# A change to a kernel

A Trainium2 kernel in Tile for eight cores. Each change is traced through the code before it is run; then its result is given, and at the end why.

## The inputs

From the reference program:

~~~python
D_MODEL = 1024
BATCH = 1
SEQ = 256
DEPTH = 1
DEC_BATCH = 1
DEC_SEQ = 512
PAST_LEN = 128
D_MIX = D_MODEL
MLA_HEADS = 8
MLA_NOPE = 64
MLA_ROPE = 32
MLA_V = 64
Q_RANK = 256
KV_RANK = 128
DIFF_HEADS = 4
DIFF_HEAD_DIM = 64
DIFF_ROT = DIFF_HEAD_DIM // 4
ROPE_THETA = 500000.0
Q_BLOCK = 128
N_GROUPS = 4
EXPERTS_PER_GROUP = 8
N_EXPERTS = N_GROUPS * EXPERTS_PER_GROUP
TOP_K_IN_GROUP = 2
EXPERT_FF = 256
EPS = 1e-6
D_DIFF_QK = DIFF_HEADS * 2 * DIFF_HEAD_DIM
D_DIFF_V = DIFF_HEADS * 2 * DIFF_HEAD_DIM
SPLIT_POINTS = (Q_RANK, Q_RANK + KV_RANK, Q_RANK + KV_RANK + MLA_ROPE,
                Q_RANK + KV_RANK + MLA_ROPE + D_DIFF_QK,
                Q_RANK + KV_RANK + MLA_ROPE + 2 * D_DIFF_QK)
D_IN = Q_RANK + KV_RANK + MLA_ROPE + 2 * D_DIFF_QK + D_DIFF_V
kernel_name = "hybrid_mla_diffattn_hmoe_encoder"
~~~

The reference program's inputs, by name, type and shape, before any split over the cores:

~~~text
x_prompt: bfloat16 [1, 256, 1024]
x_sample: bfloat16 [1, 512, 1024]
attn_norm: bfloat16 [1, 1024]
w_in: bfloat16 [1, 1024, 1952]
q_norm: bfloat16 [1, 256]
w_uq: bfloat16 [1, 256, 768]
kv_norm: bfloat16 [1, 128]
w_ukv: bfloat16 [1, 128, 1024]
diff_lq1: bfloat16 [1, 64]
diff_lk1: bfloat16 [1, 64]
diff_lq2: bfloat16 [1, 64]
diff_lk2: bfloat16 [1, 64]
diff_subln: bfloat16 [1, 128]
w_out: bfloat16 [1, 1024, 1024]
ffn_norm: bfloat16 [1, 1024]
router_group: bfloat16 [1, 1024, 4]
router_group_bias: bfloat16 [1, 4]
router_expert: bfloat16 [1, 1024, 32]
router_expert_bias: bfloat16 [1, 32]
w_gate: bfloat16 [1, 32, 1024, 256]
w_up: bfloat16 [1, 32, 1024, 256]
w_down: bfloat16 [1, 32, 256, 1024]
final_norm: bfloat16 [1024]
~~~

## The kernel

This version passes the check below. Parts that the changes do not touch are left out, as marked.

~~~python
import numpy as np
import concourse.tile as tile
import concourse.bass as bass
from concourse import mybir
C8 = ("core_a", "core_b", "hbm")
BF = mybir.dt.bfloat16
F16 = mybir.dt.float16
F32 = mybir.dt.float32
F32R = mybir.dt.float32r
ACT = mybir.ActivationFunctionType
OP = mybir.AluOpType
AX = mybir.AxisListType
GROUPS = [list(range(8))]
EPS = 1e-6
SLOTS = 388
CAP = 386
I32 = mybir.dt.int32
U16 = mybir.dt.uint16
LAMBDA_INIT = 0.8 - 0.6 * float(np.exp(-0.0))
def input_shard_spec():
    return {
        "w_uq": (None, None, C8),
        "w_ukv": (None, None, C8),
    }
def _rope_tab(n, rot):
    half = rot // 2
    inv = 500000.0 ** (-np.arange(half, dtype=np.float32) / np.float32(half))
    ang = np.arange(n, dtype=np.float32)[:, None] * inv[None, :].astype(np.float32)
    c, s = np.cos(ang).astype(np.float32), np.sin(ang).astype(np.float32)
    return np.concatenate([c, c], 1), np.concatenate([-s, s], 1)
def kernel(tc, ins, outs):
    nc = tc.nc
    PE, DVE, ACTE, POOL, SP = nc.tensor, nc.vector, nc.scalar, nc.gpsimd, nc.sync
# ... lines 34 to 58 left out
    with ExitStack() as es:
# ... lines 60 to 65 left out
        def psum(tag, shape, dt=F32):
            return pp.tile(shape, dt, name=tag, tag=tag, bufs=1 if tag == "acc" else 2)
        dmy = pp.tile([128, 512], F32, name="dmy", tag="dmy", bufs=1)
        def warm(n, rhs):
            with tc.high_priority(-4000):
                for _ in range(n):
                    PE.matmul(dmy[:, 0:rhs.shape[-1]], lhsT=ones_b[:], rhs=rhs, start=True, stop=True)
        idf = cp.tile([128, 128], F32, name="idf")
        gv = cp.tile([128, 30], BF, name="gv")
# ... lines 75 to 83 left out
        wlat = wp.tile([128, 8, 416], BF, name="wlat")
        wd = wp.tile([128, 8, 256], BF, name="wdiff")
        xts = [ap.tile([128, 1024], BF, name=f"xt{i}") for i in range(6)]
        def xload(i):
            src = ins["x_prompt"][0, i * 128:(i + 1) * 128, :] if i < 2 else ins["x_sample"][0, (i - 2) * 128:(i - 1) * 128, :]
            SP.dma_start(out=xts[i][:], in_=src)
# ... lines 90 to 96 left out
        xo = ap.tile([96, 1024], BF, name="xo")
# ... lines 98 to 103 left out
        ocst = cp.tile([96, 64], F32, name="ocst")
        SP.dma_start(out=ocst[:], in_=t_ocs[bass.ds(pid * 96, 96), :])
        dcst = cp.tile([128, 6, 32], F32, name="dcst")
        SP.dma_start(out=dcst[:], in_=t_dcs[:, :].rearrange("p (i c) -> p i c", i=6))
        mcst = cp.tile([128, 2, 768], F32, name="mcst")
        SP.dma_start(out=mcst[64:96], in_=t_mcs[:, :].rearrange("p (i c) -> p i c", i=2))
        wuq = wp.tile([128, 2, 96], BF, name="wuq")
        SP.dma_start(out=wuq[:], in_=ins["w_uq"][0].rearrange("(p k) n -> p k n", k=2))
        wukv = wp.tile([128, 128], BF, name="wukv")
        SP.dma_start(out=wukv[:], in_=ins["w_ukv"][0])
        lamv = cp.tile([128, 4, 64], BF, name="lamv")
        for j, n in enumerate(["diff_lq1", "diff_lk1", "diff_lq2", "diff_lk2"]):
            SP.dma_start(out=lamv[:, j, :], in_=ins[n][0:1, :].to_broadcast([128, 64]))
        rw = wp.tile([128, 8, 36], BF, name="rw")
        SP.dma_start(out=rw[:, :, 0:4], in_=ins["router_group"][0].rearrange("(p k) n -> p k n", k=8))
        SP.dma_start(out=rw[:, :, 4:36], in_=ins["router_expert"][0].rearrange("(p k) n -> p k n", k=8))
        rb = cp.tile([96, 36], BF, name="rb")
        SP.dma_start(out=rb[:, 0:4], in_=ins["router_group_bias"][0:1, :].to_broadcast([96, 4]))
        SP.dma_start(out=rb[:, 4:36], in_=ins["router_expert_bias"][0:1, :].to_broadcast([96, 32]))
        fng = cp.tile([96, 1024], BF, name="fng")
        SP.dma_start(out=fng[:], in_=ins["final_norm"].rearrange("(o n) -> o n", o=1).to_broadcast([96, 1024]))
        wout = wp.tile([128, 8, 1024], BF, name="wout")
        for h in range(2):
            SP.dma_start(out=wout[:, 4 * (1 - h):4 * (1 - h) + 4, :], in_=ins["w_out"][0].rearrange("(k p) n -> p k n", p=128)[:, 4 * (1 - h):4 * (1 - h) + 4, :])
        wg = wp.tile([128, 4, 8, 256], BF, name="wg")
        wu = wp.tile([128, 4, 8, 256], BF, name="wu")
        wdn = wp.tile([128, 4, 2, 1024], BF, name="wdn")
        rth = cp.tile([128, 640], F16, name="rth")
        SP.dma_start(out=rth[:], in_=t_rt[:, :])
        idb = cp.tile([128, 128], BF, name="idb")
        DVE.tensor_copy(idb[:], idf[:])
        idh = cp.tile([128, 128], F16, name="idh")
        DVE.tensor_copy(idh[:], idf[:])
        ones_b = cp.tile([128, 128], BF, name="ones_b")
        POOL.memset(ones_b[:], 1.0)
        wones = cp.tile([128, 256], BF, name="wones")
        POOL.memset(wones[:], 1.0)
        wones2 = cp.tile([128, 256], BF, name="wones2")
        POOL.memset(wones2[:], 1.0)
        ones_h = cp.tile([128, 128], F16, name="ones_h")
        POOL.memset(ones_h[:], 1.0)
        ones_f = cp.tile([128, 128], F32, name="ones_f")
        POOL.memset(ones_f[:], 1.0)
        ones_r = cp.tile([128, 128], F32R, name="ones_r")
        DVE.tensor_copy(ones_r[:], ones_f[:])
        g = cp.tile([128, 28], F32, name="g")
        DVE.tensor_copy(g[:, 0:8], gv[:, 0:8])
        DVE.tensor_copy(g[:, 8:28], gv[:, 8:28])
        epst = cp.tile([128, 1], F32, name="epst")
        POOL.memset(epst[:], EPS)
        up1 = rth[:, 0:96]
        lp = cp.tile([128, 2, 64], F32, name="lp")
        DVE.tensor_tensor(lp[:], in0=lamv[:, 0::2, :], in1=lamv[:, 1::2, :], op=OP.mult)
        ls = cp.tile([128, 2], F32, name="ls")
        DVE.reduce_sum(ls[:], lp[:], axis=AX.X)
        le = cp.tile([128, 2], F32, name="le")
        ACTE.activation(le[:], ls[:], ACT.Exp)
        nlam = cp.tile([128, 1], F32, name="nlam")
        DVE.scalar_tensor_tensor(nlam[:], in0=le[:, 1:2], scalar=-LAMBDA_INIT, in1=le[:, 0:1], op0=OP.add, op1=OP.subtract)
        warm(30, wones[:])
        def rstd_of(out, ssq, n):
            np_ = out.shape[0]
            ACTE.activation(out, ssq, ACT.Ln, bias=epst[:np_, 0:1], scale=1.0 / n)
            ACTE.activation(out, out, ACT.Exp, scale=-0.5)
        junk = ap.tile([128, 1024], BF, name="junk")
        junk2 = ap.tile([128, 1024], BF, name="junk2")
        ssq = ap.tile([128, 7], F32, name="ssq")
        rst = ap.tile([128, 7], F32, name="rst")
        xoT = cp.tile([128, 8, 96], BF, name="xoT")
        def gained(xt, n, keep):
            tp = psum("st", [128, 8, n], BF)
            for k in range(8):
                PE.transpose(tp[:, k, :], xt[:n, k::8], idb[:n, :n])
            f = xp.tile([128, 8, n], F32, name="xf", tag="xf", bufs=1)
            DVE.tensor_tensor(f[:], in0=tp[:], in1=g[:, 0:8].unsqueeze(2).to_broadcast([128, 8, n]), op=OP.mult)
            ACTE.copy(keep[:], tp[:])
            hi = xp.tile([128, 8, n], BF, name="xh", tag="xh", bufs=1)
            ACTE.copy(hi[:], f[:])
            lo = xp.tile([128, 8, n], BF, name="xl", tag="xl", bufs=1)
            DVE.tensor_tensor(lo[:], in0=f[:], in1=hi[:], op=OP.subtract)
            return hi, lo
        wdh = wp.tile([128, 8, 256], BF, name="wdh")
        wdl = wp.tile([128, 8, 256], BF, name="wdl")
# ... lines 187 to 190 left out
        wdf = xp.tile([128, 2, 256], F32, name="wdf", tag="xf", bufs=1)
        POOL.tensor_tensor(wdf[:], in0=wd[:, 6:8, :], in1=g[:, 6:8].unsqueeze(2).to_broadcast([128, 2, 256]), op=OP.mult)
        POOL.tensor_tensor(wdl[:, 6:8, :], in0=wdf[:], in1=wdh[:, 6:8, :], op=OP.subtract)
        qk = ap.tile([128, 6, 128], F32, name="qk")
        vdh = ap.tile([128, 6, 128], F16, name="vdh")
        vdl = ap.tile([128, 6, 128], F16, name="vdl")
        qk4 = qk[:].rearrange("p i (c d) -> p i c d", c=2)
        r1 = ap.tile([128, 6, 2, 16], F32, name="r1")
        r2 = ap.tile([128, 6, 2, 16], F32, name="r2")
        qhl = ap.tile([128, 6, 128], F16, name="qhl")
        khh = ap.tile([128, 6, 128], F16, name="khh")
        kll = ap.tile([128, 6, 128], F16, name="kll")
        qT = ap.tile([128, 768], F16, name="qT")
        kTh = ap.tile([128, 768], F16, name="kTh")
        kTl = ap.tile([128, 768], F16, name="kTl")
        def xproj(i):
# ... lines 207 to 209 left out
            xT = xp.tile([128, 8, 128], BF, name="xT", tag="xT", bufs=3)
# ... lines 211 to 227 left out
            def tab(lo_, hi_):
                return dcst[:, s_, lo_:hi_].unsqueeze(2).to_broadcast([128, n, 2, hi_ - lo_])
# ... lines 230 to 252 left out
        c = ap.tile([96, 512], F32, name="c")
        POOL.memset(c[:, 384:512], 0.0)
        DVE.tensor_scalar(c[:, 0:384], in0=lat[:, 0:384], scalar1=rst[:96, 6:7], scalar2=None, op0=OP.mult)
        kpe = ap.tile([96, 32], F32, name="kpe")
        DVE.tensor_scalar(kpe[:], in0=lat[:, 384:416], scalar1=rst[:96, 6:7], scalar2=None, op0=OP.mult)
        csq = ap.tile([96, 2], F32, name="csq")
        ACTE.activation(junk[:96, 0:256], c[:, 0:256], ACT.Square, accum_out=csq[:, 0:1])
        ACTE.activation(junk[:96, 256:384], c[:, 256:384], ACT.Square, accum_out=csq[:, 1:2])
        crs = ap.tile([96, 2], F32, name="crs")
# ... lines 262 to 265 left out
        kt1 = ap.tile([96, 32], F32, name="kt1")
        kt2 = ap.tile([96, 32], F32, name="kt2")
# ... lines 268 to 275 left out
        ctf = ap.tile([128, 4, 96], F32, name="ctf")
        ACTE.copy(ctf[:, 3, :], ctp[:, 3, :])
        DVE.tensor_tensor(ctf[:, 0:3, :], in0=ctp[:, 0:3, :], in1=g[:, 24:27].unsqueeze(2).to_broadcast([128, 3, 96]), op=OP.mult)
        cth = ap.tile([128, 2, 4, 96], F16, name="cth")
        ACTE.copy(cth[:, 0], ctf[:])
        DVE.tensor_tensor(cth[:, 1], in0=ctf[:], in1=cth[:, 0], op=OP.subtract)
        call = ap.tile([128, 8, 2, 4, 96], F16, name="call")
        with tc.collective(replica_groups=GROUPS, shared_outs=[call[:]], sems=1) as cc:
            (recv,) = cc.sems
            inc = cc.remote_dma_broadcast_einops(call[:].rearrange("p r a b c -> p r (a b c)"), cth[:].rearrange("p a b c -> p (a b c)"), remote_sem=recv, repeat="R p f -> S p R f")
            cc.wait_inc(recv, inc, acquire=[call[:]])
        xproj(5)
        qkfinish(2, 6)
# ... lines 289 to 291 left out
        REG = [(0, 256), (256, 512)]
        def attention(nm, s_pairs, v_parts, scale, dst):
            for (c0, n) in ((256, 512), (0, 256)):
                i0, nt = c0 // 128, n // 128
                ops = psum("acc", [128, n])
                for q in range(nt):
# ... lines 298 to 301 left out
                    mx = xp.tile([128, 4], F32, name="mx" + nm, tag="mx", bufs=3)
                    DVE.tensor_reduce(mx[:, 0:1], sp[:], axis=AX.X, op=OP.max, negate=True)
                    DVE.tensor_scalar(mx[:, 1:2], in0=mx[:, 0:1], scalar1=scale, scalar2=None, op0=OP.mult)
                    P = xp.tile([128, 512], F16, name="P" + nm, tag="P", bufs=3)
                    ACTE.activation(P[:, 0:n], sp[:], ACT.Exp, bias=mx[:, 1:2], scale=scale, accum_out=mx[:, 2:3])
                    DVE.reciprocal(mx[:, 3:4], mx[:, 2:3])
                    DVE.tensor_scalar(P[:, 0:n], in0=P[:, 0:n], scalar1=mx[:, 3:4], scalar2=None, op0=OP.mult)
                    warm(4, P[:, 0:256])
                    tp = psum("st", [128, nt, 128], F16)
                    for kt in range(nt):
                        PE.transpose(tp[:, kt, :], P[:, kt * 128:kt * 128 + 128], idh[:])
                    PT = xp.tile([128, 4, 128], F16, name="PT" + nm, tag="PT", bufs=3)
                    (ACTE.copy if q % 2 == 0 else DVE.tensor_copy)(PT[:, 0:nt, :], tp[:])
                    for kt in range(nt):
                        for j, v in enumerate(v_parts):
                            PE.matmul(ops[:, q * 128:(q + 1) * 128], lhsT=v[:, i0 + kt, :], rhs=PT[:, kt, :], start=(kt == 0 and j == 0), stop=(kt == nt - 1 and j == len(v_parts) - 1))
                f0, f1 = (0, 32) if c0 == 0 else (32, 96)
                ACTE.copy(dst[:, :, f0:f1], ops[:].rearrange("p (s f) -> p s f", s=8))
        def gated(dma, after):
            tc.add_manual_dep(dma.ins, after.ins.name, mybir.DependencyInfo(mybir.DependencyClass.Sync, mybir.DependencyReason.DATA), reason="load after exchange")
        def alltoall(dst, src):
            with tc.collective(replica_groups=GROUPS, shared_outs=[dst[:]], sems=1) as cc:
                (recv,) = cc.sems
                inc = cc.remote_dma_broadcast_einops(dst[:], src[:], remote_sem=recv, rearrange="R p S f -> S p R f")
                cc.wait_inc(recv, inc, acquire=[dst[:]])
        ALL = slice(0, 128)
        od = ap.tile([128, 8, 96], F32, name="od")
        attention("d", [(qT, kTh, ALL), (qT, kTl, ALL)], [vdh, vdl], 0.125, od)
        ed = cp.tile([128, 8, 96], F32, name="ed")
        alltoall(ed, od)
        wrot = wp.tile([128, 2, 32], BF, name="wrot")
        DVE.tensor_scalar(wrot[:, :, 0:16], in0=wuq[:, :, 80:96], scalar1=-1.0, scalar2=None, op0=OP.mult)
        DVE.tensor_copy(wrot[:, :, 16:32], wuq[:, :, 64:80])
        wv2 = wp.tile([128, 128], BF, name="wv2")
        DVE.tensor_copy(wv2[:, 0:64], wukv[:, 64:128])
        DVE.tensor_copy(wv2[:, 64:128], wukv[:, 64:128])
        qmh = ap.tile([96, 768], F16, name="qmh")
        qml = ap.tile([96, 768], F16, name="qml")
        kmh = ap.tile([96, 768], F16, name="kmh")
        kml = ap.tile([96, 768], F16, name="kml")
        qmf = ap.tile([96, 768], F32, name="qmf")
        qt1 = ap.tile([96, 512], F32, name="qt1")
        vmh = ap.tile([128, 6, 128], F16, name="vmh")
        vml = ap.tile([128, 6, 128], F16, name="vml")
        def cat(c0):
            return (0, 32) if c0 == 0 else (32, 96)
        call_seen = None
        for (c0, n) in REG[::-1]:
            f0, f1 = cat(c0)
            qp = psum("tp", [96, n])
            qr = psum("tp", [96, n])
            kp = psum("tp", [64, n])
            for j in range(2):
                for hl in range(2):
                    PE.matmul(qp[:], lhsT=wuq[:, j, :], rhs=call[:, :, hl, j, f0:f1], start=(j == 0 and hl == 0), stop=(j == 1 and hl == 1))
            for j in range(2):
                for hl in range(2):
                    PE.matmul(qr[64:96, :], lhsT=wrot[:, j, :], rhs=call[:, :, hl, j, f0:f1], start=(j == 0 and hl == 0), stop=(j == 1 and hl == 1))
            for hl in range(2):
                PE.matmul(kp[:], lhsT=wukv[:, 0:64], rhs=call[:, :, hl, 2, f0:f1], start=(hl == 0), stop=(hl == 1))
            cs = slice(c0, c0 + n)
            DVE.tensor_tensor(qmf[64:96, cs], in0=qp[64:96, :], in1=mcst[64:96, 0, cs], op=OP.mult)
            DVE.tensor_tensor(qt1[64:96, 0:n], in0=qr[64:96, :], in1=mcst[64:96, 1, cs], op=OP.mult)
            ACTE.copy(qmf[0:64, cs], qp[0:64, :])
            DVE.tensor_tensor(qmf[64:96, cs], in0=qmf[64:96, cs], in1=qt1[64:96, 0:n], op=OP.add)
            DVE.tensor_copy(qmh[:, cs], qmf[:, cs])
            POOL.tensor_tensor(qml[:, cs], in0=qmf[:, cs], in1=qmh[:, cs], op=OP.subtract)
            ACTE.copy(kmh[0:64, cs], kp[:])
            DVE.tensor_tensor(kml[0:64, cs], in0=kp[:], in1=kmh[0:64, cs], op=OP.subtract)
            for hl, dstk in enumerate((kmh, kml)):
                krope = POOL.tensor_copy(dstk[64:96, cs].rearrange("p (s f) -> p s f", s=8), call[64:96, :, hl, 3, f0:f1])
                if call_seen is None:
                    call_seen = krope
                    for e in (1, 0, 2, 3):
                        gated(SP.dma_start(out=wg[:, e], in_=ins["w_gate"][0, bass.ds(pid + 8 * e, 1)].rearrange("o (p k) n -> p (o k) n", k=8)), krope)
                        gated(SP.dma_start(out=wu[:, e], in_=ins["w_up"][0, bass.ds(pid + 8 * e, 1)].rearrange("o (p k) n -> p (o k) n", k=8)), krope)
        ckn = ap.tile([128, 2, 768], F16, name="ckn")
        for hl in range(2):
            for (c0, n) in REG:
                f0, f1 = cat(c0)
                DVE.tensor_copy(ckn[:, hl, c0:c0 + n].rearrange("p (s f) -> p s f", s=8), call[:, :, hl, 2, f0:f1])
        for (i0, i1) in ((2, 6), (0, 2)):
            vp = psum("tp", [128, i1 - i0, 128])
            for i in range(i0, i1):
                for hl in range(2):
                    PE.matmul(vp[:, i - i0, :], lhsT=ckn[:, hl, 128 * i:128 * i + 128], rhs=wv2[:], start=(hl == 0), stop=(hl == 1))
            ACTE.copy(vmh[:, i0:i1, :], vp[:])
            DVE.tensor_tensor(vml[:, i0:i1, :], in0=vp[:], in1=vmh[:, i0:i1, :], op=OP.subtract)
        om = ap.tile([128, 8, 96], F32, name="om")
        K96 = slice(0, 96)
        attention("m", [(qmh, kmh, K96), (qml, kmh, K96), (qmh, kml, K96)], [vmh, vml], float(96 ** -0.5), om)
        mxh = cp.tile([128, 8, 96], F16, name="mxh")
        mxl = cp.tile([128, 8, 96], F16, name="mxl")
        of = cp.tile([128, 4, 96], F32, name="of")
        dseen = DVE.scalar_tensor_tensor(of[:], in0=ed[:, 1::2, :], scalar=nlam[:, 0:1], in1=ed[:, 0::2, :], op0=OP.mult, op1=OP.add)
        for e in (1, 0, 2, 3):
            gated(SP.dma_start(out=wdn[:, e], in_=ins["w_down"][0, bass.ds(pid + 8 * e, 1)].rearrange("o (p k) n -> p (o k) n", k=2)), dseen)
        osq = cp.tile([128, 4, 96], F32R, name="osq")
        DVE.tensor_tensor(osq[:], in0=of[:], in1=of[:], op=OP.mult)
        oms = psum("mm", [128, 4 * 96])
        PE.matmul(oms[:], lhsT=ones_r[:], rhs=osq[:].rearrange("p h f -> p (h f)"), start=True, stop=True)
        ors = cp.tile([128, 4, 96], F32, name="ors")
        rstd_of(ors[:].rearrange("p h f -> p (h f)"), oms[:], 128)
        DVE.tensor_tensor(of[:], in0=of[:], in1=ors[:], op=OP.mult)
        sgl = cp.tile([128, 1], F32, name="sgl")
        DVE.tensor_scalar(sgl[:], in0=g[:, 27:28], scalar1=1.0 - LAMBDA_INIT, scalar2=None, op0=OP.mult)
        DVE.tensor_scalar(of[:], in0=of[:], scalar1=sgl[:, 0:1], scalar2=None, op0=OP.mult)
        ACTE.copy(mxh[:, 4:8, :], of[:])
        DVE.tensor_tensor(mxl[:, 4:8, :], in0=of[:], in1=mxh[:, 4:8, :], op=OP.subtract)
        po = [psum("tp", [128, 4, 96]) for _ in range(2)]
        def outproj(mh, kts):
            for m in range(4):
                mm = mh * 4 + m
                for t in (mxh, mxl):
                    for kt in kts:
                        PE.matmul(po[mh][:, m, :], lhsT=wout[:, kt, mm::8], rhs=t[:, kt, :], start=(m == 0 and kt == 4 and t is mxh), stop=(m == 3 and kt == 3 and t is mxl))
        outproj(0, [4, 5, 6, 7])
        outproj(1, [4, 5, 6, 7])
        em = cp.tile([128, 8, 96], F32, name="em")
        alltoall(em, om)
        es1.close()
        ap = es.enter_context(tc.sbuf_pool(name="act2", bufs=1, reuse_waits="tile"))
        for par in range(2):
            rows = slice(64 * par, 64 * par + 64)
            (ACTE.copy if par else DVE.tensor_copy)(mxh[rows, 0:4, :], em[rows, par::2, :])
        for par in range(2):
            rows = slice(64 * par, 64 * par + 64)
            DVE.tensor_tensor(mxl[rows, 0:4, :], in0=em[rows, par::2, :], in1=mxh[rows, 0:4, :], op=OP.subtract)
        x2 = ap.tile([128, 8, 96], F32, name="x2")
        t32 = ap.tile([128, 8, 96], F32, name="t32")
        thi = ap.tile([128, 8, 96], BF, name="thi")
        tlo = ap.tile([128, 8, 96], BF, name="tlo")
        xsq = ap.tile([128, 8, 96], F32R, name="xsq")
        lg = psum("mm", [96, 36])
        sb_ = psum("st", [128, 96])
        sc_ = psum("mm", [96, 2])
        tall = [ap.tile([128, 8, 96, 4], BF, name=f"tall{h}", tag=f"tall{h}") for h in range(2)]
        gl = ap.tile([96, 8, 4], F32, name="gl")
        gbc = ap.tile([128, 8, 96], BF, name="gbc")
        x1 = ExitStack()
        cc = x1.enter_context(tc.collective(replica_groups=GROUPS, shared_outs=[tall[0][:], tall[1][:], gl[:], gbc[:]], sems=4))
        outproj(0, [0, 1, 2, 3])
        outproj(1, [0, 1, 2, 3])
        for h in range(2):
            hs = slice(4 * h, 4 * h + 4)
            DVE.tensor_tensor(x2[:, hs, :], in0=po[h][:], in1=xoT[:, hs, :], op=OP.add)
            ACTE.activation(xsq[:, hs, :], x2[:, hs, :], ACT.Square)
            DVE.tensor_tensor(t32[:, hs, :], in0=x2[:, hs, :], in1=g[:, 8 + 4 * h:12 + 4 * h].unsqueeze(2).to_broadcast([128, 4, 96]), op=OP.mult)
            for k in range(4 * h, 4 * h + 4):
                PE.matmul(sc_[:], lhsT=xsq[:, k, :], rhs=ones_r[:, 0:2], start=(k == 0), stop=(k == 7))
            ACTE.copy(thi[:, hs, :], t32[:, hs, :])
            DVE.tensor_tensor(tlo[:, hs, :], in0=t32[:, hs, :], in1=thi[:, hs, :], op=OP.subtract)
            for t in (thi, tlo):
                for k in range(4 * h, 4 * h + 4):
                    PE.matmul(lg[:], lhsT=t[:, k, :], rhs=rw[:, k, :], start=(k == 0 and t is thi), stop=(k == 7 and t is tlo))
            for k in range(4 * h, 4 * h + 4):
                PE.matmul(sb_[:], lhsT=ones_r[:], rhs=xsq[:, k, :], start=(k == 0), stop=(k == 7))
        rsc = ap.tile([96, 1], F32, name="rsc")
        rstd_of(rsc[:], sc_[:, 0:1], 1024)
        rsb = ap.tile([128, 96], F32, name="rsb")
        rstd_of(rsb[:], sb_[:], 1024)
        def send(c_, sem, out, in_, **kw):
            assert c_.remote_dma_broadcast_einops(out, in_, remote_sem=sem, **kw) == 16
        lgs = ap.tile([96, 36], F32, name="lgs")
        DVE.scalar_tensor_tensor(lgs[:], in0=lg[:], scalar=rsc[:, 0:1], in1=rb[:], op0=OP.mult, op1=OP.add)
        ngm = ap.tile([96, 1], F32, name="ngm")
        DVE.tensor_reduce(ngm[:], lgs[:, 0:4], axis=AX.X, op=OP.max, negate=True)
        ge = ap.tile([96, 4], F32, name="ge")
        gs = ap.tile([96, 1], F32, name="gs")
        ACTE.activation(ge[:], lgs[:, 0:4], ACT.Exp, bias=ngm[:, 0:1], accum_out=gs[:])
        goh = ap.tile([96, 4], F32, name="goh")
        DVE.tensor_scalar(goh[:], in0=lgs[:, 0:4], scalar1=ngm[:, 0:1], scalar2=0.0, op0=OP.add, op1=OP.is_ge)
        wsel = ap.tile([96, 8, 4], F32, name="wsel")
        el_v = lgs[:, 4:36].rearrange("p (g e) -> p e g", g=4)
        DVE.tensor_tensor(wsel[:], in0=el_v, in1=goh[:].unsqueeze(1).to_broadcast([96, 8, 4]), op=OP.mult)
        wl = ap.tile([96, 8], F32, name="wl")
        DVE.reduce_sum(wl[:], wsel[:], axis=AX.X)
        w8 = ap.tile([96, 8], F32, name="w8")
        DVE.max(w8[:], wl[:])
        nw = ap.tile([96, 1], F32, name="nw")
        DVE.tensor_scalar(nw[:], in0=w8[:, 0:1], scalar1=-1.0, scalar2=None, op0=OP.mult)
        we = ap.tile([96, 8], F32, name="we")
        ACTE.activation(we[:], wl[:], ACT.Exp, bias=nw[:, 0:1])
        wm = ap.tile([96, 8], F32, name="wm")
        ws = ap.tile([96, 1], F32, name="ws")
        DVE.scalar_tensor_tensor(wm[:], in0=wl[:], scalar=w8[:, 1:2], in1=we[:], op0=OP.is_ge, op1=OP.mult, accum_out=ws[:])
        den = ap.tile([96, 1], F32, name="den")
        DVE.tensor_tensor(den[:], in0=ws[:], in1=gs[:], op=OP.mult)
        rden = ap.tile([96, 1], F32, name="rden")
        DVE.reciprocal(rden[:], den[:])
        gates = ap.tile([96, 8, 4], F32, name="gates")
        DVE.scalar_tensor_tensor(gates[:], in0=wm[:].unsqueeze(2).to_broadcast([96, 8, 4]), scalar=rden[:, 0:1], in1=goh[:].unsqueeze(1).to_broadcast([96, 8, 4]), op0=OP.mult, op1=OP.mult)
        send(cc, cc.sems[0], gl[:], gates[:], rearrange="R p S f -> S p R f")
        for h in range(2):
            tb = ap.tile([128, 96, 4], BF, name=f"tb{h}")
            DVE.tensor_tensor(tb[:].rearrange("p t k -> p k t"), in0=t32[:, 4 * h:4 * h + 4, :], in1=rsb[:].unsqueeze(1).to_broadcast([128, 4, 96]), op=OP.mult)
            send(cc, cc.sems[1 + h], tall[h][:].rearrange("p r a b -> p r (a b)"), tb[:].rearrange("p a b -> p (a b)"), repeat="R p f -> S p R f")
        cc.wait_inc(cc.sems[0], 16, acquire=[gl[:]])
        wmb = ap.tile([96, 8], BF, name="wmb")
        DVE.tensor_scalar(wmb[:], in0=wm[:], scalar1=rden[:, 0:1], scalar2=None, op0=OP.mult)
        gps = ap.tile([128, 8, 96], BF, name="gps")
        for h in range(2):
            gp = psum("tp", [128, 4, 96])
            for c_ in range(4):
                PE.matmul(gp[:, c_, :], lhsT=wmb[:, 4 * h + c_:4 * h + c_ + 1].to_broadcast([96, 128]), rhs=idb[:96, :96], start=True, stop=True)
            ACTE.copy(gps[:, 4 * h:4 * h + 4, :], gp[:])
        send(cc, cc.sems[3], gbc[:], gps[:], rearrange="R p S f -> S p R f")
        cc.wait_inc(cc.sems[1], 16, acquire=[tall[0][:]])
        cc.wait_inc(cc.sems[2], 16, acquire=[tall[1][:]])
        cc.wait_inc(cc.sems[3], 16, acquire=[gbc[:]])
        x1.close()
        BIG = 16384.0
        M = ap.tile([96, 4, 8], F16, name="M")
        DVE.tensor_scalar(M[:], in0=gl[:].rearrange("p r g -> p g r"), scalar1=0.0, scalar2=None, op0=OP.is_gt)
        Mf = M[:].rearrange("p g r -> p (g r)")
        Mi = ap.tile([96, 32], F16, name="Mi")
        DVE.tensor_tensor_scan(Mi[:], ones_h[:96, 0:32], Mf, 0.0, op0=OP.mult, op1=OP.add)
        qp_ = psum("mm", [96, 32])
        PE.matmul(qp_[:], lhsT=up1[:96, :], rhs=Mf, start=True, stop=False)
        PE.matmul(qp_[:], lhsT=ones_h[:96, :96], rhs=Mi[:], start=False, stop=True)
        cum = psum("st", [96, 4])
        PE.matmul(cum[:], lhsT=ones_h[:96, :96], rhs=Mi[:, 7::8], start=True, stop=True)
        NY = 2 * SLOTS + 1
        ys = [ap.tile([128, NY, 2], BF, name=f"ys{q}") for q in range(4)]
        for q in range(4):
            POOL.memset(ys[q][:, SLOTS:NY, :], 0.0)
        jidx = ap.tile([128, 48], U16, name="jidx")
        slz0 = ap.tile([96, 8], F32, name="slz0")
        def book(base, xg, gs_, nm):
            cl = ap.tile([96, 4], F32, name="cl" + nm, tag="clr")
            DVE.tensor_scalar(cl[:], in0=cum[:], scalar1=float(-base), scalar2=0.0, op0=OP.add, op1=OP.max)
            DVE.tensor_scalar(cl[:], in0=cl[:], scalar1=float(CAP), scalar2=None, op0=OP.min)
            sR = ap.tile([96, 1], F32, name="sR" + nm, tag="sRr")
            DVE.tensor_scalar(sR[:], in0=cl[:, 3:4], scalar1=-1.0, scalar2=float(SLOTS - 1 - base) - BIG, op0=OP.mult, op1=OP.add)
            MA = ap.tile([96, 4, 8], F32, name="MA" + nm, tag="MAr")
            q3 = qp_[:].rearrange("p (g r) -> p g r", g=4)
            if base == 0:
                DVE.scalar_tensor_tensor(MA[:], in0=q3, scalar=float(CAP), in1=M[:], op0=OP.is_lt, op1=OP.mult)
            else:
                DVE.scalar_tensor_tensor(MA[:], in0=q3, scalar=float(base), in1=M[:], op0=OP.is_ge, op1=OP.mult)
            qs = ap.tile([96, 4, 8], F32, name="qs" + nm, tag="qsr")
            DVE.scalar_tensor_tensor(qs[:, 0:2, :], in0=q3[:, 0:2, :], scalar=float(1 - base) - BIG, in1=MA[:, 0:2, :], op0=OP.add, op1=OP.mult)
            DVE.scalar_tensor_tensor(qs[:, 2:4, :], in0=q3[:, 2:4, :], scalar=sR[:, 0:1], in1=MA[:, 2:4, :], op0=OP.add, op1=OP.mult)
            sl = ap.tile([96, 8], F32, name="sl" + nm, tag="slr")
            DVE.reduce_sum(sl[:], qs[:].rearrange("p g r -> p r g"), axis=AX.X)
            sli = ap.tile([96, 8], I32, name="sli" + nm, tag="slir")
            DVE.tensor_scalar(sli[:], in0=sl[:], scalar1=BIG, scalar2=None, op0=OP.add)
            lo = ap.tile([96, 8], I32, name="lo" + nm, tag="lor")
            DVE.tensor_scalar(lo[:], in0=sli[:], scalar1=15, scalar2=None, op0=OP.bitwise_and)
            hi = ap.tile([96, 8], I32, name="hi" + nm, tag="hir")
            DVE.tensor_scalar(hi[:], in0=sli[:], scalar1=4, scalar2=None, op0=OP.arith_shift_right)
            A = ap.tile([96, 8, 16], F16, name="A" + nm, tag="Ar")
            DVE.tensor_tensor(A[:], in0=rth[:96, 96:112].unsqueeze(1).to_broadcast([96, 8, 16]), in1=lo[:].unsqueeze(2).to_broadcast([96, 8, 16]), op=OP.is_equal)
            A2 = ap.tile([96, 8, 16], F16, name="A2" + nm, tag="A2r")
            DVE.tensor_tensor(A2[:], in0=A[:], in1=rth[:96, 224:352].rearrange("p (r c) -> p r c", r=8), op=OP.mult)
            B = ap.tile([96, 8, 25], F16, name="B" + nm, tag="Br")
            DVE.tensor_tensor(B[:], in0=rth[:96, 424:449].unsqueeze(1).to_broadcast([96, 8, 25]), in1=hi[:].unsqueeze(2).to_broadcast([96, 8, 25]), op=OP.is_equal)
            ip0 = psum("mm", [16, 25])
            for r in range(8):
                PE.matmul(ip0[:], lhsT=A2[:, r, :], rhs=B[:, r, :], start=(r == 0), stop=(r == 7))
            i16 = ap.tile([16, 25], F16, name="i16" + nm, tag="i16r")
            DVE.tensor_copy(i16[:], ip0[:])
            ip = psum("mm", [128, 25])
            PE.matmul(ip[:], lhsT=rth[:16, 449:577], rhs=i16[:], start=True, stop=True)
            i4 = ap.tile([128, 25], U16, name="i4" + nm, tag="i4r")
            DVE.tensor_scalar(i4[:], in0=ip[:], scalar1=2.0, scalar2=None, op0=OP.mult)
            i1 = ap.tile([128, 25], U16, name="i1" + nm, tag="i1r")
            DVE.tensor_copy(i1[:], ip[:])
            if base == 0:
                ACTE.copy(wones2[:, 0:25], ip[:])
                warm(14, wones2[:])
            for h in range(2):
                POOL.indirect_copy(xg[h].bitcast(F32)[:, 0:389, :], tall[h][:].rearrange("p r t k -> p (r t) k").bitcast(F32), i4[:, 0:25], True)
            POOL.indirect_copy(gs_[:, 0:390], gbc[:].rearrange("p r t -> p (r t)"), i1[:, 0:25], True)
            wd4 = ap.tile([96, 4], F32, name="wd4" + nm, tag="wd4r")
            DVE.tensor_scalar(wd4[:, 0:2], in0=cl[:, 0:2], scalar1=1.0, scalar2=None, op0=OP.add)
            DVE.tensor_scalar(wd4[:, 2:4], in0=cl[:, 1:3], scalar1=cl[:, 3:4], scalar2=-1.0, op0=OP.subtract, op1=OP.mult)
            wi = ap.tile([1, 4], I32, name="wi" + nm)
            DVE.tensor_copy(wi[:, 0:2], wd4[0:1, 0:2])
            DVE.tensor_scalar(wi[:, 2:4], in0=wd4[0:1, 2:4], scalar1=1.0, scalar2=None, op0=OP.add)
            slz = slz0 if base == 0 else ap.tile([96, 8], F32, name="slzb")
            DVE.tensor_scalar(slz[:], in0=sl[:], scalar1=BIG, scalar2=float(SLOTS), op0=OP.add, op1=OP.min)
            if base:
                sm1 = ap.tile([96, 8], F32, name="sm1")
                DVE.tensor_scalar(sm1[:], in0=slz[:], scalar1=1.0, scalar2=None, op0=OP.add)
                DVE.scalar_tensor_tensor(sm1[:], in0=slz[:], scalar=float(SLOTS), in1=sm1[:], op0=OP.is_lt, op1=OP.mult)
                DVE.tensor_tensor(slz[:], in0=slz0[:], in1=sm1[:], op=OP.add)
            C6 = ap.tile([96, 8, 6], F16, name="C6" + nm, tag="C6r")
            DVE.tensor_tensor(C6[:], in0=slz[:].unsqueeze(2).to_broadcast([96, 8, 6]), in1=rth[:96, 577:583].unsqueeze(1).to_broadcast([96, 8, 6]), op=OP.mult)
            jp = psum("tp", [128, 48])
            PE.matmul(jp[:], lhsT=rth[:96, 449:577], rhs=C6[:].rearrange("p r c -> p (r c)"), start=True, stop=True)
            DVE.tensor_copy(jidx[:], jp[:])
            return wi
        def fwd(t, j):
            return t[:, 0:SLOTS] if j < 2 else t[:, SLOTS - 1::-1]
        def experts(xg, gs_, wi, c0, nm, done):
            sr = []
            for j in range(4):
                n = PE.value_load(wi[0:1, j:j + 1], min_val=1, max_val=SLOTS - 1)
                sgn = 1 if j < 2 else -1
                a8, a1 = PE.shape_register(2 * j), PE.shape_register(2 * j + 1)
                PE.move_shape([a8, a1], [[(4 * sgn, n)], [(sgn, n)]])
                sr.append((a8, a1))
            hh = ap.tile([128, 2, SLOTS], BF, name="hh" + nm, tag="hhr")
            pg = [psum("mm", [128, SLOTS]) for _ in range(2)]
            pu = [psum("st", [128, SLOTS]) for _ in range(2)]
            for t in (*pg, *pu):
                ACTE.copy(t[:], zer[:])
            def gu(w_, p_, fh, e, k, start, stop):
                PE.matmul(fwd(p_, e).shape_from_register(sr[e][1]), lhsT=w_[:, e, k, fh::2], rhs=fwd(xg[k // 4][:, :, k % 4], e).shape_from_register(sr[e][0]), start=start, stop=stop)
            for fh in range(2):
                for w_, p_ in ((wg, pg[fh]), (wu, pu[fh])):
                    for e in (1, 2):
                        for k in range(4):
                            gu(w_, p_, fh, e, k, k == 0 and e == 1, False)
            for fh in range(2):
                for w_, p_ in ((wg, pg[fh]), (wu, pu[fh])):
                    for e in (1, 2):
                        for k in range(4, 8):
                            gu(w_, p_, fh, e, k, False, k == 7 and e == 2)
                    for e in (0, 3):
                        for k in range(8):
                            gu(w_, p_, fh, e, k, k == 0 and e == 0, k == 7 and e == 3)
                sg = ap.tile([128, SLOTS], BF, name="sg" + nm, tag="sg", bufs=2)
                silu = ACTE.activation(sg[:], pg[fh][:], ACT.Silu)
                if fh == 1 and c0 == 0:
                    pre = ACTE.preload_act_table_set("natural_log_exp_and_others")
                    gated(pre, silu)
                sg2 = ap.tile([128, SLOTS], BF, name="sg2" + nm, tag="sg2", bufs=2)
                DVE.tensor_tensor(sg2[:], in0=sg[:], in1=gs_[:, 0:SLOTS], op=OP.mult)
                DVE.tensor_tensor(hh[:, fh, :], in0=sg2[:], in1=pu[fh][:], op=OP.mult)
            TAGS = ["tp", "acc", "tp", "mm", "st", "mm", "st", "tp"]
            for q in range(4):
                for m2 in range(2):
                    m = 2 * q + m2
                    py = psum(TAGS[m], [128, SLOTS])
                    if m % 2:
                        DVE.memset(py[:], 0.0)
                    else:
                        ACTE.copy(py[:], zer[:])
                    for e in (1, 2, 0, 3):
                        for fh in range(2):
                            PE.matmul(fwd(py, e).shape_from_register(sr[e][1]), lhsT=wdn[:, e, fh, m::8], rhs=fwd(hh[:, fh, :], e).shape_from_register(sr[e][1]), start=(fh == 0 and e in (1, 0)), stop=(fh == 1 and e in (2, 3)))
                    (ACTE.copy if m % 2 else DVE.tensor_copy)(ys[q][:, c0:c0 + SLOTS, m2], py[:])
                done(q)
        zer = ap.tile([128, SLOTS], BF, name="zer")
        POOL.memset(zer[:], 0.0)
        toti = ap.tile([1, 1], I32, name="toti")
        DVE.tensor_copy(toti[:], cum[0:1, 3:4])
        xga = [ap.tile([128, 400, 4], BF, name=f"xg{h}a", tag=f"xga{h}") for h in range(2)]
        gsa = ap.tile([128, 400], BF, name="gsa")
        wia = book(0, [t[:] for t in xga], gsa, "a")
        x2t = ap.tile([96, 8, 128], F32, name="x2t")
        for h in range(2):
            xt_ = psum("tp", [96, 4, 128])
            for k in range(4):
                PE.transpose(xt_[:, k, :], x2[:, 4 * h + k, :], idf[:])
            ACTE.copy(x2t[:, 4 * h:4 * h + 4, :], xt_[:])
        total = nc.values_load(toti[0:1, 0:1], min_val=0, max_val=768)
        with tc.If(total > CAP):
            xb = ap.tile([128, 8, 1024], BF, name="xb", tag="fin_")
# ... lines 663 to 665 left out
            wib = book(CAP, xgb, gsb, "b")
            experts(xgb, gsb, wib, SLOTS + 1, "b", lambda q: None)
        ydt = [ap.tile([128, 400, 4], BF, name=f"yd{q}", tag=f"xga{q}") if q < 2 else ap.tile([128, 400, 4], BF, name=f"yd{q}") for q in range(4)]
        yd = [t[:].rearrange("p s k -> p (s k)")[:, 0:1536].rearrange("p (r t m) -> p r t m", r=8, m=2) for t in ydt]
        yr = [ap.tile([128, 8, 96, 4], BF, name=f"yr{h}", tag=f"tall{h}") for h in range(2)]
        yrq = [yr[q // 2][:].rearrange("p r t m -> p (r t m)")[:, 1536 * (q % 2):1536 * (q % 2) + 1536].rearrange("p (r t m) -> p r t m", r=8, m=2) for q in range(4)]
        fin_ = ap.tile([128, 8, 1024], BF, name="fin", tag="fin_")
        fin = fin_[:96]
        x3x = ExitStack()
        cc = x3x.enter_context(tc.collective(replica_groups=GROUPS, shared_outs=[yr[0][:], yr[1][:], fin], sems=5))
        def back(q):
            POOL.indirect_copy(yd[q].rearrange("p r t m -> p (r t) m").bitcast(F32), ys[q][:].bitcast(F32), jidx[:, 0:48], True)
            send(cc, cc.sems[q], yrq[q].rearrange("p r t m -> p r (t m)"), yd[q].rearrange("p r t m -> p r (t m)"), rearrange="R p S f -> S p R f")
        experts([t[:] for t in xga], gsa, wia, 0, "a", back)
        warm(12, yd[3][:, 0:2].rearrange("p r t m -> p (r t m)")[:, 0:256])
        x3 = ap.tile([96, 8, 128], F32, name="x3")
        sq = ap.tile([96, 2, 128], BF, name="sq")
        fs = ap.tile([96, 6], F32, name="fs")
        yt = ap.tile([96, 128, 8], BF, name="yt")
        fngv = fng[:].rearrange("t (p k) -> t k p", k=8)
        for q in range(4):
            cc.wait_inc(cc.sems[q], 16, acquire=[yrq[q]])
            pz = psum("mm", [96, 2, 128])
            for m in range(2):
                for r in range(8):
                    PE.matmul(pz[:, m, :], lhsT=yrq[q][:, r, :, m], rhs=idb[:], start=(r == 0), stop=(r == 7))
            hs = slice(2 * q, 2 * q + 2)
            DVE.tensor_tensor(x3[:, hs, :], in0=pz[:], in1=x2t[:, hs, :], op=OP.add)
            ACTE.activation(sq[:], x3[:, hs, :], ACT.Square, accum_out=fs[:, q:q + 1])
            DVE.tensor_tensor(x3[:, hs, :], in0=x3[:, hs, :], in1=fngv[:, hs, :], op=OP.mult)
        DVE.reduce_sum(fs[:, 4:5], fs[:, 0:4], axis=AX.X)
        rstd_of(fs[:, 5:6], fs[:, 4:5], 1024)
        ytv = yt[:].rearrange("t p k -> t k p")
        ACTE.activation(ytv[:, 0:4, :], x3[:, 0:4, :], ACT.Copy, scale=fs[:, 5:6])
        DVE.tensor_scalar(ytv[:, 4:8, :], in0=x3[:, 4:8, :], scalar1=fs[:, 5:6], scalar2=None, op0=OP.mult)
        send(cc, cc.sems[4], fin, yt[:].rearrange("p q k -> p (q k)"), repeat="R p f -> S p R f")
        cc.wait_inc(cc.sems[4], 16, acquire=[fin])
        x3x.close()
        SP.dma_start(out=outs[0][0].rearrange("(r p) d -> p r d", p=32), in_=fin[0:32])
        SP.dma_start(out=outs[1][0].rearrange("(r p) d -> p r d", p=64), in_=fin[32:96])
~~~

## The check

Each version is built for the chip and then run in the instruction-level simulator with its race detector on. The run must end, and the outputs must be finite and agree with the reference within bounds. A version can fail by a data race, a semaphore race, a deadlock, NaN or inf, wrong values, a read of memory that it has not written, or a refusal by the build. The simulator fills memory that was never written with NaN and refuses most reads of bytes that still belong to an earlier tile. Tile gives a tile its slot at its first write; tiles of one tag take their slots in the order in which the code first writes them, while other ready work may be reordered; a deadlock over slots is found when the kernel is built.

## Change 1, to the kernel above

~~~diff
--- before.py
+++ after.py
@@ -462,6 +462,12 @@
         rstd_of(rsb[:], sb_[:], 1024)
         def send(c_, sem, out, in_, **kw):
             assert c_.remote_dma_broadcast_einops(out, in_, remote_sem=sem, **kw) == 16
+        tsend = []
+        for h in range(2):
+            tb = ap.tile([128, 96, 4], BF, name=f"tb{h}")
+            POOL.tensor_tensor(tb[:].rearrange("p t k -> p k t"), in0=t32[:, 4 * h:4 * h + 4, :], in1=rsb[:].unsqueeze(1).to_broadcast([128, 4, 96]), op=OP.mult)
+            tsend.append((tall[h][:].rearrange("p r a b -> p r (a b)"), tb[:].rearrange("p a b -> p (a b)")))
+        send(cc, cc.sems[1], *tsend[0], repeat="R p f -> S p R f")
         lgs = ap.tile([96, 36], F32, name="lgs")
         DVE.scalar_tensor_tensor(lgs[:], in0=lg[:], scalar=rsc[:, 0:1], in1=rb[:], op0=OP.mult, op1=OP.add)
         ngm = ap.tile([96, 1], F32, name="ngm")
@@ -492,10 +498,7 @@
         gates = ap.tile([96, 8, 4], F32, name="gates")
         DVE.scalar_tensor_tensor(gates[:], in0=wm[:].unsqueeze(2).to_broadcast([96, 8, 4]), scalar=rden[:, 0:1], in1=goh[:].unsqueeze(1).to_broadcast([96, 8, 4]), op0=OP.mult, op1=OP.mult)
         send(cc, cc.sems[0], gl[:], gates[:], rearrange="R p S f -> S p R f")
-        for h in range(2):
-            tb = ap.tile([128, 96, 4], BF, name=f"tb{h}")
-            DVE.tensor_tensor(tb[:].rearrange("p t k -> p k t"), in0=t32[:, 4 * h:4 * h + 4, :], in1=rsb[:].unsqueeze(1).to_broadcast([128, 4, 96]), op=OP.mult)
-            send(cc, cc.sems[1 + h], tall[h][:].rearrange("p r a b -> p r (a b)"), tb[:].rearrange("p a b -> p (a b)"), repeat="R p f -> S p R f")
+        send(cc, cc.sems[2], *tsend[1], repeat="R p f -> S p R f")
         cc.wait_inc(cc.sems[0], 16, acquire=[gl[:]])
         wmb = ap.tile([96, 8], BF, name="wmb")
         DVE.tensor_scalar(wmb[:], in0=wm[:], scalar1=rden[:, 0:1], scalar2=None, op0=OP.mult)
@@ -505,6 +508,13 @@
             for c_ in range(4):
                 PE.matmul(gp[:, c_, :], lhsT=wmb[:, 4 * h + c_:4 * h + c_ + 1].to_broadcast([96, 128]), rhs=idb[:96, :96], start=True, stop=True)
             ACTE.copy(gps[:, 4 * h:4 * h + 4, :], gp[:])
+        x2t = ap.tile([96, 8, 128], F32, name="x2t")
+        for h in range(2):
+            xt_ = psum("tp", [96, 4, 128])
+            for k in range(4):
+                PE.transpose(xt_[:, k, :], x2[:, 4 * h + k, :], idf[:])
+            x2c = ACTE.copy(x2t[:, 4 * h:4 * h + 4, :], xt_[:])
+        gated(ACTE.preload_act_table_set("silu_and_others"), x2c)
         send(cc, cc.sems[3], gbc[:], gps[:], rearrange="R p S f -> S p R f")
         cc.wait_inc(cc.sems[1], 16, acquire=[tall[0][:]])
         cc.wait_inc(cc.sems[2], 16, acquire=[tall[1][:]])
@@ -569,7 +579,7 @@
             DVE.tensor_copy(i1[:], ip[:])
             if base == 0:
                 ACTE.copy(wones2[:, 0:25], ip[:])
-                warm(14, wones2[:])
+                warm(5, wones2[:])
             for h in range(2):
                 POOL.indirect_copy(xg[h].bitcast(F32)[:, 0:389, :], tall[h][:].rearrange("p r t k -> p (r t) k").bitcast(F32), i4[:, 0:25], True)
             POOL.indirect_copy(gs_[:, 0:390], gbc[:].rearrange("p r t -> p (r t)"), i1[:, 0:25], True)
@@ -605,45 +615,44 @@
             hh = ap.tile([128, 2, SLOTS], BF, name="hh" + nm, tag="hhr")
             pg = [psum("mm", [128, SLOTS]) for _ in range(2)]
             pu = [psum("st", [128, SLOTS]) for _ in range(2)]
-            for t in (*pg, *pu):
-                ACTE.copy(t[:], zer[:])
+            for t in (*pu, *pg):
+                DVE.memset(t[:], 0.0)
             def gu(w_, p_, fh, e, k, start, stop):
                 PE.matmul(fwd(p_, e).shape_from_register(sr[e][1]), lhsT=w_[:, e, k, fh::2], rhs=fwd(xg[k // 4][:, :, k % 4], e).shape_from_register(sr[e][0]), start=start, stop=stop)
             for fh in range(2):
-                for w_, p_ in ((wg, pg[fh]), (wu, pu[fh])):
+                for w_, p_ in ((wu, pu[fh]), (wg, pg[fh])):
                     for e in (1, 2):
                         for k in range(4):
                             gu(w_, p_, fh, e, k, k == 0 and e == 1, False)
             for fh in range(2):
-                for w_, p_ in ((wg, pg[fh]), (wu, pu[fh])):
+                for w_, p_ in ((wu, pu[fh]), (wg, pg[fh])):
                     for e in (1, 2):
                         for k in range(4, 8):
                             gu(w_, p_, fh, e, k, False, k == 7 and e == 2)
                     for e in (0, 3):
                         for k in range(8):
                             gu(w_, p_, fh, e, k, k == 0 and e == 0, k == 7 and e == 3)
+                ug = ap.tile([128, SLOTS], BF, name="ug" + nm, tag="sg2", bufs=2)
+                DVE.tensor_tensor(ug[:], in0=pu[fh][:], in1=gs_[:, 0:SLOTS], op=OP.mult)
                 sg = ap.tile([128, SLOTS], BF, name="sg" + nm, tag="sg", bufs=2)
-                silu = ACTE.activation(sg[:], pg[fh][:], ACT.Silu)
-                if fh == 1 and c0 == 0:
-                    pre = ACTE.preload_act_table_set("natural_log_exp_and_others")
-                    gated(pre, silu)
-                sg2 = ap.tile([128, SLOTS], BF, name="sg2" + nm, tag="sg2", bufs=2)
-                DVE.tensor_tensor(sg2[:], in0=sg[:], in1=gs_[:, 0:SLOTS], op=OP.mult)
-                DVE.tensor_tensor(hh[:, fh, :], in0=sg2[:], in1=pu[fh][:], op=OP.mult)
+                ACTE.activation(sg[:], pg[fh][:], ACT.Silu)
+                DVE.tensor_tensor(hh[:, fh, :], in0=sg[:], in1=ug[:], op=OP.mult)
             TAGS = ["tp", "acc", "tp", "mm", "st", "mm", "st", "tp"]
             for q in range(4):
                 for m2 in range(2):
                     m = 2 * q + m2
                     py = psum(TAGS[m], [128, SLOTS])
-                    if m % 2:
+                    if m in (5, 6):
+                        ACTE.copy(py[:], zer[:])
+                    else:
                         DVE.memset(py[:], 0.0)
-                    else:
-                        ACTE.copy(py[:], zer[:])
                     for e in (1, 2, 0, 3):
                         for fh in range(2):
                             PE.matmul(fwd(py, e).shape_from_register(sr[e][1]), lhsT=wdn[:, e, fh, m::8], rhs=fwd(hh[:, fh, :], e).shape_from_register(sr[e][1]), start=(fh == 0 and e in (1, 0)), stop=(fh == 1 and e in (2, 3)))
-                    (ACTE.copy if m % 2 else DVE.tensor_copy)(ys[q][:, c0:c0 + SLOTS, m2], py[:])
+                    cp_ = (ACTE.copy if m % 2 else DVE.tensor_copy)(ys[q][:, c0:c0 + SLOTS, m2], py[:])
                 done(q)
+            if c0 == 0:
+                gated(ACTE.preload_act_table_set("natural_log_exp_and_others"), cp_)
         zer = ap.tile([128, SLOTS], BF, name="zer")
         POOL.memset(zer[:], 0.0)
         toti = ap.tile([1, 1], I32, name="toti")
@@ -651,12 +660,6 @@
         xga = [ap.tile([128, 400, 4], BF, name=f"xg{h}a", tag=f"xga{h}") for h in range(2)]
         gsa = ap.tile([128, 400], BF, name="gsa")
         wia = book(0, [t[:] for t in xga], gsa, "a")
-        x2t = ap.tile([96, 8, 128], F32, name="x2t")
-        for h in range(2):
-            xt_ = psum("tp", [96, 4, 128])
-            for k in range(4):
-                PE.transpose(xt_[:, k, :], x2[:, 4 * h + k, :], idf[:])
-            ACTE.copy(x2t[:, 4 * h:4 * h + 4, :], xt_[:])
         total = nc.values_load(toti[0:1, 0:1], min_val=0, max_val=768)
         with tc.If(total > CAP):
             xb = ap.tile([128, 8, 1024], BF, name="xb", tag="fin_")
@@ -677,7 +680,7 @@
             POOL.indirect_copy(yd[q].rearrange("p r t m -> p (r t) m").bitcast(F32), ys[q][:].bitcast(F32), jidx[:, 0:48], True)
             send(cc, cc.sems[q], yrq[q].rearrange("p r t m -> p r (t m)"), yd[q].rearrange("p r t m -> p r (t m)"), rearrange="R p S f -> S p R f")
         experts([t[:] for t in xga], gsa, wia, 0, "a", back)
-        warm(12, yd[3][:, 0:2].rearrange("p r t m -> p (r t m)")[:, 0:256])
+        warm(12, yd[1][:, 0:2].rearrange("p r t m -> p (r t m)")[:, 0:256])
         x3 = ap.tile([96, 8, 128], F32, name="x3")
         sq = ap.tile([96, 2, 128], BF, name="sq")
         fs = ap.tile([96, 6], F32, name="fs")
@@ -692,12 +695,15 @@
             hs = slice(2 * q, 2 * q + 2)
             DVE.tensor_tensor(x3[:, hs, :], in0=pz[:], in1=x2t[:, hs, :], op=OP.add)
             ACTE.activation(sq[:], x3[:, hs, :], ACT.Square, accum_out=fs[:, q:q + 1])
+            if q == 2:
+                DVE.reduce_sum(fs[:, 4:5], fs[:, 0:3], axis=AX.X)
+                DVE.tensor_scalar(fs[:, 4:5], in0=fs[:, 4:5], scalar1=1.0 / 1024, scalar2=EPS, op0=OP.mult, op1=OP.add)
             DVE.tensor_tensor(x3[:, hs, :], in0=x3[:, hs, :], in1=fngv[:, hs, :], op=OP.mult)
-        DVE.reduce_sum(fs[:, 4:5], fs[:, 0:4], axis=AX.X)
-        rstd_of(fs[:, 5:6], fs[:, 4:5], 1024)
+        ACTE.activation(fs[:, 5:6], fs[:, 3:4], ACT.Ln, bias=fs[:, 4:5], scale=1.0 / 1024)
+        ACTE.activation(fs[:, 5:6], fs[:, 5:6], ACT.Exp, scale=-0.5)
         ytv = yt[:].rearrange("t p k -> t k p")
-        ACTE.activation(ytv[:, 0:4, :], x3[:, 0:4, :], ACT.Copy, scale=fs[:, 5:6])
-        DVE.tensor_scalar(ytv[:, 4:8, :], in0=x3[:, 4:8, :], scalar1=fs[:, 5:6], scalar2=None, op0=OP.mult)
+        ACTE.activation(ytv[:, 0:3, :], x3[:, 0:3, :], ACT.Copy, scale=fs[:, 5:6])
+        DVE.tensor_scalar(ytv[:, 3:8, :], in0=x3[:, 3:8, :], scalar1=fs[:, 5:6], scalar2=None, op0=OP.mult)
         send(cc, cc.sems[4], fin, yt[:].rearrange("p q k -> p (q k)"), repeat="R p f -> S p R f")
         cc.wait_inc(cc.sems[4], 16, acquire=[fin])
         x3x.close()
~~~

### Trace

1. Hunks in order.
   - a: `tb` for both halves moves from DVE to POOL and ahead of the router. The send on `cc.sems[1]` goes first.
   - b: the old loop becomes a single send on `cc.sems[2]`.
   - c: the `x2t` transposes (tag "tp") move up before the `gbc` send, and a `silu_and_others` preload is added.
   - d: `warm` goes from 14 to 5.
   - e: in `experts`, DVE zeroes `pu` and `pg`, up runs before gate, `ug` takes tag "sg2", the zeroing engines of `py` change, and the log/exp preload moves to the end.
   - f: the old `x2t` block goes.
   - g: the last `warm` reads `yd[1]`.
   - h: the final norm folds columns 0 to 2 of `fs` early, and the split of `yt` becomes 3/5.

2. Is the POOL `tb` legal? `POOL.tensor_tensor(tb[:].rearrange("p t k -> p k t"), in0=t32[...], in1=rsb[:]...)` has two F32 inputs and a BF output, all `ap` tiles in SBUF, so the Trainium skill's bar on GpSimd touching PSUM (page "PSUM — Partial Sum Buffer") is not met. Shapes are [128,4,96] on all three. `rsb` is written by `rstd_of(rsb[:], sb_[:], 1024)`, printed just above. `t32` is written per half in the earlier loop: half 0 reads k 0..3 and half 1 reads 4..7. All bytes have writers.

3. Do the two `tb` tiles share a slot, so that the deferred send of half 1 reads other bytes? The names are `tb0` and `tb1`, and no tag merges them; in the old loop they were named the same way. `tsend[1]` keeps an AP of `tb1`, which nothing writes again. `send(cc, cc.sems[1], *tsend[0], repeat=...)` unpacks to `out, in_` in the order of the signature. Closed.

4. Semaphores of the first exchange. The sends use sems 1, 0, 2, 3, each once, with the assertion of 16. The waits are `wait_inc(cc.sems[0], 16, acquire=[gl[:]])`, then 1, 2 and 3 with `tall[0]`, `tall[1]` and `gbc`. Every wait keeps its own single increment source, and every core issues the same order. Could the early send on sem 1 block the gate send? Its source `tb0` depends on `rsb` and `t32` and on nothing received in this collective. No circle arises. `tall` is in `shared_outs` of the collective, which is entered before `outproj(0, [0, 1, 2, 3])`, so the target is covered as before.

5. Slots of "tp" (two). The order of first writes is now `po[0]`, `po[1]`, `gp` h=0, `gp` h=1, `xt_` h=0, `xt_` h=1, then `jp`. `po` is last read by the `x2` additions, and `gp` by `ACTE.copy(gps...)`. `xt_` h=0 takes the bank of `gp` h=0 after that copy, and is freed by the copy into `x2t`. `jp` then follows. None of these consumers waits on a later "tp" tile, so there is no cycle. Each `xt_` is [96,4,128] F32, 2048 bytes, one bank. The transpose has `x2` [128,96] as input and `idf` as identity, output [96,128]; the lines themselves are unchanged.

6. Does `x2t` read finished data? `x2` is written by DVE for both halves before the router, and is not rewritten. `x2t` is next read by the final addition `in1=x2t[:, hs, :]`. Closed by the single declaration left after hunk f.

7. The new preload: could Exp or Ln run under the silu set? `gated(ACTE.preload_act_table_set("silu_and_others"), x2c)` puts it after the second `x2t` copy. By tag order that copy follows both `gp` tiles, which need `wmb`, hence `wm`, hence `we`'s Exp. `ge` feeds `gs`, then `den` and `rden`, which `wmb` also needs, so that Exp is earlier too; so is the Ln/Exp of `rsc`, which feeds `lgs`. Only the Ln/Exp of `rsb` is not on that chain. Would that break values? The Trainium skill (page "ScalarE: Activation LUTs") says a compiler pass puts a load before every activation that needs one, so a late one would cost a reload. Is the set name known to the builder? The skill's list of sets is partial and does not name it; this stays a small residual risk of a refusal. `gated` uses `.ins`, which the passing code already used on a preload.

8. The accumulators in `experts`. `for t in (*pu, *pg): DVE.memset(t[:], 0.0)` writes F32 PSUM from VectorE, a 4-byte dtype, allowed. Within tag "mm" the order is still `pg[0]`, `pg[1]`, and within "st" `pu[0]`, `pu[1]`. Four tiles live in four banks. For `pu[0]`: e=1, k=0 has start, e=1 k=1..3 and e=2 k=0..3 add, later k=4..7, then e=0, k=0 starts again. Swapping the pairs changes the order between banks only, so no start flag clears another tile's bits.

9. `ug`: `in0=pu[fh][:]` is PSUM and `in1=gs_[:, 0:SLOTS]` SBUF, one PSUM input, legal. All 388 columns of `pu` are zeroed first, and `gs_` has 390 columns filled. Tag "sg2" has two slots of the same [128,388] BF shape as before; trips fh=0 and fh=1 take one each, and each is freed by its `hh` product. Does the product hold? silu(pg)·(pu·gate) equals the old (silu·gate)·pu, with one bf16 rounding in another place of equal size.

10. `py`: m=0,1,2,3,4,7 are memset by DVE, and 5 and 6 copied from `zer`, so each of the eight is zeroed once. `zer` is written by POOL before either call. `cp_` after the loop is m=7, an ACT copy; the preload hangs on it and only for c0==0. It waits on nothing later. Silu inside the branch for c0=389 keeps the silu set.

11. `warm(12, yd[1][:, 0:2]...)`: 2·96·2 = 384 columns, of which 256 are read. `back(1)` fills 768 pairs, 1536 elements, of that tile through `jidx[:, 0:48]` (48·16 = 768). Read beside a send that also only reads. Written before reading; `dmy` has its own bank.

12. The final norm. At q=2, `fs[:, 0:3]` holds the sums of q=0,1,2, each from `accum_out=fs[:, q:q + 1]`. Column 4 becomes S/1024 + EPS. After q=3, Ln of `fs[:, 3:4]`/1024 plus bias `fs[:, 4:5]` gives ln(total/1024 + EPS), then Exp with -0.5. That is algebraically the old rstd, with EPS counted once. Is column 4 rewritten or column 3 read early? The Ln stands after the loop and reads column 3, so Tile's tracking orders it behind the q=3 Square. The DVE reduce-then-scale pair on column 4 is likewise tracked.

13. `ytv[:, 0:3]` by ACT and `3:8` by DVE cover 8 of 8, and both read `x3` after the fng product. `fs[:, 5:6]` is written first.

14. Weighing: no step ended in a fault. The riskiest new access is the early send of `tb0` into `tall[0]`, closed by its own semaphore, `cc.wait_inc(cc.sems[1], 16, acquire=[tall[0][:]])`. What remains is the unlisted set name and the builder's handling of an extra preload inside the collective. The forecast is a pass.

Verdict before the run: it passes the check (chance of passing: 86 in 100).

### Result

The version passed the check.

## Why change 1 passed

A near version read memory that it had not written, or went out of bounds:

~~~text
concourse.bass_interp.WorkerFailure: Worker process crashed during simulation: 1 (exit code 1), 2 (exit code 1), 3 (exit code 1), 4 (exit code 1), 5 (exit code 1), 6 (exit code 1), 7 (exit code 1), 8 (exit code 1)
Worker 1 raised RuntimeError: Attempt to read data for psum tensor st_1878 (id: 91) accessed memory that's potentially conflicting with
- st_445 (line 67, id: 10)
- st_998 (line 67, id: 53)
~~~

From that version to this one:

~~~diff
--- before.py
+++ after.py
@@ -616,4 +616,6 @@
             pg = [psum("mm", [128, SLOTS]) for _ in range(2)]
             pu = [psum("st", [128, SLOTS]) for _ in range(2)]
+            for t in (*pu, *pg):
+                DVE.memset(t[:], 0.0)
             def gu(w_, p_, fh, e, k, start, stop):
                 PE.matmul(fwd(p_, e).shape_from_register(sr[e][1]), lhsT=w_[:, e, k, fh::2], rhs=fwd(xg[k // 4][:, :, k % 4], e).shape_from_register(sr[e][0]), start=start, stop=stop)
@@ -641,12 +643,17 @@
                     m = 2 * q + m2
                     py = psum(TAGS[m], [128, SLOTS])
+                    if m in (5, 6):
+                        ACTE.copy(py[:], zer[:])
+                    else:
+                        DVE.memset(py[:], 0.0)
                     for e in (1, 2, 0, 3):
                         for fh in range(2):
                             PE.matmul(fwd(py, e).shape_from_register(sr[e][1]), lhsT=wdn[:, e, fh, m::8], rhs=fwd(hh[:, fh, :], e).shape_from_register(sr[e][1]), start=(fh == 0 and e in (1, 0)), stop=(fh == 1 and e in (2, 3)))
                     cp_ = (ACTE.copy if m % 2 else DVE.tensor_copy)(ys[q][:, c0:c0 + SLOTS, m2], py[:])
+                done(q)
             if c0 == 0:
                 gated(ACTE.preload_act_table_set("natural_log_exp_and_others"), cp_)
-            for q in range(4):
-                done(q)
+        zer = ap.tile([128, SLOTS], BF, name="zer")
+        POOL.memset(zer[:], 0.0)
         toti = ap.tile([1, 1], I32, name="toti")
         DVE.tensor_copy(toti[:], cum[0:1, 3:4])
~~~

The riskiest place is the expert accumulators. Their matmuls write a register-held number of columns, while the read takes all 388. In the first pass over `pu` and `pg`, expert 1 writes `cl[1]+1` columns from the left and expert 2 `cl[3]-cl[1]+1` from the right, `cl[3]+2` in all. With `cl[3]` below 386 a gap stays in the middle. Experts 0 and 3 lie inside those ranges. `DVE.tensor_tensor(ug[:], in0=pu[fh][:], ...)` and the Silu read the gap too.

`DVE.memset(t[:], 0.0)` over `(*pu, *pg)` gives every column a writer before any matmul; the `py` zeroing does the same in the second stage. The near version lacks both. Its message refuses a read of `st_1878` because its bytes may still belong to `st_445` and `st_998`, earlier tiles by their names of tag "st". That tile is likely a `pu`, the first "st" tile read full width in `experts`; the message names no instruction, and a `py` of tag "st" (m=4 or 6) would fail alike.

The deciding rule is the checker's: it refuses most reads of bytes that still belong to an earlier tile. The kernel before the change was protected by `ACTE.copy(t[:], zer[:])`. Harm on a chip from the near version is not run.

The trace in hindsight. Step 9 decided it with "All 388 columns of `pu` are zeroed first", and step 10 did so for `py`; neither said that the matmuls leave a gap of 386 - `cl[3]` columns, which is why zeroing matters. Step 14 ranked the early `tb0` send highest instead.

Step 8 is false in "e=2 k=0..3 add": e=2, k=0 meets columns whose bits e=1's start cleared, since the ranges do not overlap, so it overwrites; only k=1..3 add. Values are unchanged.

The result settles the doubts of steps 7 and 14 about the set name `silu_and_others` and, in step 14, the extra preload in the collective: the build accepted both.

To carry over. When a change moves or swaps the zeroing of PSUM tiles whose matmul widths come from registers, check that each tile read at full width still has a full-width writer first, since the matmuls may leave a gap.
